# Hybrid stick-breaking attention and SSD layer step with gated per-layer embedding

A Trainium2 kernel in Tile, and a series of changes to it. Each change is traced through the code, then its result is given.

`project` streams weight blocks through `wp`, splits each into a rounded high part and a remainder, and accumulates three matmuls per 128 × 128 piece in PSUM, by default over eight groups of activations. Attention heads, SSD groups and row conversions are Python generators: `start` puts them in `pending`, and `tick`, called once per group in `project` unless `ticks=False`, advances them so that their instructions interleave with the matmuls. After `phase.close()`, the rest of the output projection and the gated embedding run from the pools `wk2` and `ug2`. `to_token_rows` transposes 32 × 32 blocks and stores token-major rows to the DRAM tiles `m_rows` and `t_rows`; `make_base` and `fetch_rows` load them back for the final sums. Dependencies recorded from tile accesses in code order place the semaphores, while `bufs` slots bound how many tiles of a tag are live.

## The inputs

The reference program's inputs, by name, type and shape:

~~~text
x_prompt: float32 [1, 256, 4096]
x_sample: float32 [1, 64, 4096]
cache_k: float32 [1, 1, 128, 16, 128]
cache_v: float32 [1, 1, 128, 16, 128]
state_conv: float32 [1, 1, 3, 4096]
state_ssd: float32 [1, 1, 32, 64, 128]
p_prompt: float32 [1, 1, 256, 256]
p_sample: float32 [1, 1, 64, 256]
norm_pre: float32 [1, 4096]
norm_post: float32 [1, 4096]
w_in: float32 [1, 4096, 14368]
conv_w: float32 [1, 4, 4096]
conv_b: float32 [1, 4096]
dt_bias: float32 [1, 32]
a_log: float32 [1, 32]
d_skip: float32 [1, 32]
sb_norm: float32 [1, 2048]
ssd_norm: float32 [1, 2048]
w_out: float32 [1, 4096, 4096]
w_ple_gate: float32 [1, 4096, 4096]
w_ple_proj: float32 [1, 256, 4096]
ple_norm: float32 [1, 4096]
~~~

## The kernel

This version passes the check below.

~~~python
import math
from contextlib import ExitStack
import concourse.bass as bass
import concourse.tile as tile
from concourse import mybir
from concourse.masks import make_identity
from concourse._compat import with_exitstack
F32 = mybir.dt.float32
F32R = mybir.dt.float32r
AF = mybir.ActivationFunctionType
ALU = mybir.AluOpType
PSUM = bass.MemoryType.PSUM
DRAM = bass.MemoryType.DRAM
P = 128
D = 4096
TP = 256
TS = 64
T = TP + TS
NK = D // P
KG = 4
NG = NK // KG
NCOL = 256
SSDH = 32
EPS = 1e-6
OFF_K, OFF_V, OFF_G = 2048, 4096, 6144
OFF_X, OFF_B, OFF_C, OFF_Z, OFF_DT = 8192, 10240, 11264, 12288, 14336
PLE = 256
WIN = ((0, 128), (128, 256), (192, 320))
XE = 323
XS = 259
WINX = ((0, 128), (128, 256), (195, 323))
MASKED = -(2.0 ** 100)
CLAMP = -87.0
@with_exitstack
def hymba_step(
    ctx: ExitStack, tc: tile.TileContext,
    x_prompt, x_sample, cache_k, cache_v, state_conv, state_ssd, p_prompt, p_sample,
    norm_pre, norm_post, w_in, conv_w, conv_b, dt_bias, a_log, d_skip, sb_norm, ssd_norm,
    w_out, w_ple_gate, w_ple_proj, ple_norm,
    y_prompt, y_sample, k_prompt, v_prompt, conv_prompt, ssd_prompt,
    k_sample, v_sample, conv_sample, ssd_sample,
):
    nc = tc.nc
    V, S, G, PE, SY = nc.vector, nc.scalar, nc.gpsimd, nc.tensor, nc.sync
    const = ctx.enter_context(tc.tile_pool(name="const", bufs=1))
    statp = ctx.enter_context(tc.tile_pool(name="statp", bufs=4))
    actp = ctx.enter_context(tc.tile_pool(name="actp", bufs=NG))
    wp = ctx.enter_context(tc.tile_pool(name="wp", bufs=3))
    ps = ctx.enter_context(tc.tile_pool(name="ps", bufs=4, space=PSUM))
    dram = ctx.enter_context(tc.tile_pool(name="dram", bufs=1, space=DRAM))
    phase = ExitStack()
    const1 = phase.enter_context(tc.tile_pool(name="const1", bufs=1))
    pool = {"wk": phase.enter_context(tc.tile_pool(name="wk1", bufs=1)),
            "ug": phase.enter_context(tc.tile_pool(name="ug1", bufs=4)), "w": 13, "cols": 328}
    S.preload_act_table_set("natural_log_exp_and_others")
    def small(shape=None, dtype=F32):
        return pool["wk"].tile(list(shape or (P, pool["cols"])), dtype, tag="w", name="w", bufs=pool["w"])
    def big(dtype=F32):
        return pool["wk"].tile([P, 512], dtype, tag="b", name="b", bufs=7)
    def nat():
        return pool["wk"].tile([P, 3, P], F32, tag="nat", name="nat", bufs=6)
    def keep(cols=328):
        return pool["wk"].tile([P, cols], F32, tag="keep", name="keep", bufs=8)
    def aux():
        return ps.tile([P, 512], F32, tag="aux", name="aux", bufs=4)
    def group():
        return pool["ug"].tile([P, KG, T], F32, tag="ug", name="ug")
    def stat(shape=(P, T)):
        return statp.tile(list(shape), F32, tag="stat", name="stat")
    ident = const.tile([P, P], F32, name="ident")
    make_identity(nc, ident)
    ones = const.tile([P, P], F32, name="ones")
    V.memset(ones, 1.0)
    ones_r = const1.tile([P, P], F32R, name="ones_r")
    V.tensor_copy(ones_r, ones)
    eps = const.tile([P, 1], F32, name="eps")
    V.memset(eps, EPS)
    tiny = const.tile([P, 1], F32, name="tiny")
    V.memset(tiny, 2.0 ** -62)
    shift = const.tile([P, 1], F32, name="shift")
    V.memset(shift, -62.0 * math.log(2.0))
    gt = const1.tile([P, P], F32, name="gt")
    G.memset(gt, 1.0)
    G.affine_select(out=gt, in_=gt, compare_op=ALU.is_gt, fill=0.0, base=0, pattern=[[-1, P]], channel_multiplier=1)
    stack = const.tile([P, 64], F32, name="stack")
    V.tensor_add(stack, ident[:, 0:64], ident[:, 64:128])
    gt_r = const1.tile([P, P], F32R, name="gt_r")
    V.tensor_copy(gt_r, gt)
    fold = const1.tile([64, 32], F32, name="fold")
    V.tensor_add(fold, ident[0:64, 0:32], ident[0:64, 32:64])
    cap = const1.tile([P, 512], F32, name="cap")
    G.memset(cap, -MASKED)
    for c0, n, base in ((0, 128, 0), (320, 128, 0), (448, 64, 64)):
        G.affine_select(out=cap[:, c0:c0 + n], in_=cap[:, c0:c0 + n], compare_op=ALU.is_gt,
                        fill=MASKED, base=base, pattern=[[1, n]], channel_multiplier=-1)
    G.memset(cap[0:64, 448:512], MASKED)
    le = const1.tile([P, 448], F32, name="le")
    G.memset(le, 1.0)
    for c0, n, base in ((0, 128, 0), (256, 128, 0), (384, 64, 64)):
        G.affine_select(out=le[:, c0:c0 + n], in_=le[:, c0:c0 + n], compare_op=ALU.is_ge,
                        fill=0.0, base=base, pattern=[[1, n]], channel_multiplier=-1)
    G.memset(le[0:64, 384:448], 0.0)
    late = const1.tile([P, 1], F32, name="late")
    G.memset(late, 1.0)
    G.memset(late[0:64, :], 0.0)
    def columns(pool_, parts, name):
        rows = small((P, P))
        r = 0
        for ap in parts:
            n = ap.shape[0]
            SY.dma_start(rows[r:r + n, :], ap)
            r += n
        pt = aux()
        PE.transpose(pt[:, 0:r], rows[0:r, :], ident[0:r, 0:r])
        out = pool_.tile([P, r], F32, name=name)
        V.tensor_copy(out, pt[:, 0:r])
        return out
    def rowsof(ap):
        return ap.rearrange("(t p) -> t p", p=P)
    n_pre = columns(const, [rowsof(norm_pre[0])], "n_pre")
    def weights(src, kg, c0, nk=KG):
        raw = wp.tile([P, nk, NCOL], F32, tag="raw", name="raw", bufs=4)
        SY.dma_start(raw, src[kg * nk * P:(kg + 1) * nk * P, c0:c0 + NCOL].rearrange("(k p) c -> p k c", p=P))
        hi = wp.tile([P, nk, NCOL], F32R, tag="whi", name="whi")
        lo = wp.tile([P, nk, NCOL], F32R, tag="wlo", name="wlo")
        S.copy(hi, raw)
        V.tensor_sub(lo, raw, hi.bitcast(F32))
        return hi, lo
    def three(out, whi, wlo, xhi, xlo, start, stop):
        PE.matmul(out, whi, xhi, start=start, stop=False)
        PE.matmul(out, whi, xlo, start=False, stop=False)
        PE.matmul(out, wlo, xhi, start=False, stop=stop)
    pending = []
    def start(gen, delay=0):
        pending.append([gen, delay])
    def tick():
        for p in list(pending):
            if p[1] > 0:
                p[1] -= 1
                continue
            try:
                p[1] = (next(p[0]) or 1) - 1
            except StopIteration:
                pending.remove(p)
    def drain():
        while pending:
            tick()
    def project(specs, acts, nk=KG, order=range(NG), ticks=True):
        accs = [[ps.tile([P, 512], F32, tag=tag, name="acc", bufs=4)[:, 0:T] for _ in range(2)] for *_, tag in specs]
        ahead = weights(specs[0][0], order[0], specs[0][1], nk)
        for kg in order:
            xhi, xlo = acts(kg)
            for n, ((src, c0, _), acc) in enumerate(zip(specs, accs)):
                if n == 1 and kg != order[-1]:
                    acts(order[order.index(kg) + 1])
                whi, wlo = ahead or weights(src, kg, c0, nk)
                ahead = None
                for f in range(2):
                    for j in range(nk):
                        fs = slice(f * P, (f + 1) * P)
                        three(acc[f], whi[:, j, fs], wlo[:, j, fs], xhi[:, j, :], xlo[:, j, :],
                              kg == order[0] and j == 0, kg == order[-1] and j == nk - 1)
            if ticks:
                tick()
        return accs
    def act_group():
        return (actp.tile([P, KG, T], F32R, tag="ahi", name="ahi"),
                actp.tile([P, KG, T], F32R, tag="alo", name="alo"))
    def rsqrt_mean(out, total, n, shape):
        v, t = stat(shape), stat(shape)
        S.activation(out, total, AF.Ln, scale=1.0 / n, bias=eps)
        V.tensor_scalar(v, total, 1.0 / n, EPS, ALU.mult, ALU.add)
        S.activation(out, out, AF.Exp, scale=-0.5)
        V.tensor_mul(t, out, out)
        V.scalar_tensor_tensor(out=t, in0=t, scalar=-0.5, in1=v, op0=ALU.mult, op1=ALU.mult)
        V.scalar_tensor_tensor(out=out, in0=t, scalar=1.5, in1=out, op0=ALU.add, op1=ALU.mult)
    def factor_of(sqs, n):
        r = stat()
        pt = aux()
        for i, sq in enumerate(sqs):
            PE.matmul(pt[:, 0:T], ones, sq, start=i == 0, stop=i == len(sqs) - 1)
        rsqrt_mean(r, pt[:, 0:T], n, (P, T))
        return r
    def square(sq, t, soon):
        if soon:
            S.activation(sq, t, AF.Square)
        else:
            G.tensor_mul(sq, t, t)
    class Squares:
        def __init__(self, count):
            self.count, self.n, self.sum, self.apart = count, 0, stat(), []
        def add(self, make):
            soon = self.n >= self.count - 2
            if self.n == 0:
                make(self.sum, soon)
            else:
                sq = small()[:, 0:T]
                make(sq, soon)
                if self.n < self.count - 1:
                    G.tensor_add(self.sum, self.sum, sq)
                else:
                    self.apart.append(sq)
            self.n += 1
        def parts(self):
            return [self.sum] + self.apart
    xt_dram = dram.tile([P, NK, T], F32, name="xt_dram")
    u_dram = dram.tile([P, 16, T], F32, name="u_dram")
    m_rows = dram.tile([T, D], F32, name="m_rows")
    t_rows = dram.tile([T, D], F32, name="t_rows")
    ssq = const1.tile([P, 3, NG], F32, name="ssq")
    G.memset(ssq, 1.0)
    h_groups = []
    def load_h(g):
        if g < len(h_groups):
            return h_groups[g]
        cs = slice(g * KG * P, (g + 1) * KG * P)
        xs = []
        for w in range(3):
            n = 64 if w == 2 else P
            x = big()
            SY.dma_start(x[0:n, :], x_sample[0][:, cs] if w == 2 else x_prompt[0][w * P:(w + 1) * P, cs])
            xs.append(x)
        xr = group()
        ahi, alo = act_group()
        for j in range(KG):
            kt = g * KG + j
            js = slice(j * P, (j + 1) * P)
            pt = aux()
            PE.transpose(pt[:, 0:128], xs[0][:, js], ident)
            PE.transpose(pt[:, 128:256], xs[1][:, js], ident)
            PE.transpose(pt[:, 256:320], xs[2][0:TS, js], ident[0:TS, 0:TS])
            if j % 2:
                S.copy(xr[:, j, :], pt[:, 0:T])
            else:
                V.tensor_copy(xr[:, j, :], pt[:, 0:T])
            S.activation(ahi[:, j, :], xr[:, j, :], AF.Copy, scale=n_pre[:, kt:kt + 1])
            V.scalar_tensor_tensor(out=alo[:, j, :], in0=xr[:, j, :], scalar=n_pre[:, kt:kt + 1],
                                   in1=ahi[:, j, :].bitcast(F32), op0=ALU.mult, op1=ALU.subtract)
        SY.dma_start(xt_dram[:, g * KG:(g + 1) * KG, :], xr)
        for w in range(3):
            n = 64 if w == 2 else P
            S.activation(xs[w][0:n, :], xs[w][0:n, :], AF.Square, accum_out=ssq[0:n, w, g:g + 1])
        h_groups.append((ahi, alo))
        if g == NG - 1:
            token_factors()
        return h_groups[g]
    rx = const1.tile([P, T], F32, name="rx")
    def token_factors():
        rxn, tot = (const1.tile([P, 3], F32, name=n) for n in ("rxn", "tot"))
        V.reduce_sum(tot, ssq, axis=mybir.AxisListType.X)
        rsqrt_mean(rxn, tot, D, (P, 3))
        pt = aux()
        for w, (a, b) in enumerate(((0, 128), (128, 256), (256, 320))):
            n = b - a
            diag = small((P, P))
            V.tensor_scalar_mul(diag[0:n, 0:n], ident[0:n, 0:n], rxn[0:n, w:w + 1])
            PE.matmul(pt[:, a:b], ones[0:n, :], diag[0:n, 0:n], start=True, stop=True)
        V.tensor_copy(rx, pt[:, 0:T])
    qkv0 = project([(w_in[0], 0, "acc"), (w_in[0], OFF_K, "acc"), (w_in[0], OFF_V, "aux")], load_h)
    vec1 = columns(const, [rowsof(norm_post[0]), rowsof(ple_norm[0]), rowsof(conv_b[0])], "vec1")
    n_post, n_ple, cvb = (vec1[:, i * 32:(i + 1) * 32] for i in range(3))
    vec2 = columns(const1, [rowsof(sb_norm[0]), rowsof(ssd_norm[0])]
                   + [rowsof(state_conv[0, 0, j]) for j in range(3)], "vec2")
    n_sb, n_ssd = vec2[:, 0:16], vec2[:, 16:32]
    vec3 = columns(const1, [rowsof(conv_w[0, j]) for j in range(4)], "vec3")
    def gate_in(g):
        e = small()[:, 0:g.shape[-1]]
        V.tensor_scalar_max(e, g, CLAMP)
        return e
    def gate_out(es, vals, outs):
        rs = [small()[:, 0:e.shape[-1]] for e in es]
        for e in es:
            S.activation(e, e, AF.Exp, scale=-1.0)
        for e, r in zip(es, rs):
            S.activation(r, e, AF.Ln, scale=2.0 ** -62, bias=tiny)
        for r in rs:
            S.activation(r, r, AF.Exp, scale=-1.0, bias=shift)
        for e, r in zip(es, rs):
            V.scalar_tensor_tensor(out=e, in0=e, scalar=1.0, in1=r, op0=ALU.add, op1=ALU.mult)
        for e, r in zip(es, rs):
            V.scalar_tensor_tensor(out=r, in0=e, scalar=2.0, in1=r, op0=ALU.subtract, op1=ALU.mult)
        for r, val, out in zip(rs, vals, outs):
            V.scalar_tensor_tensor(out=out, in0=r, scalar=-1.0, in1=val, op0=ALU.mult, op1=ALU.mult)
    def silu(g):
        gate_out([gate_in(g)], [g], [g])
    u_groups = [None] * 8
    usq = [Squares(16), None]
    def put_u(i, ap_mul):
        if i % KG == 0:
            u_groups[i // KG] = group()
        if i == 16:
            usq[1] = Squares(16)
        u = u_groups[i // KG][:, i % KG, :]
        ap_mul(u)
        usq[i // 16].add(lambda sq, soon: square(sq, u, soon))
        if i >= 16 and i % KG == KG - 1:
            SY.dma_start(u_dram[:, i - 16 - KG + 1:i - 16 + 1, :], u_groups[i // KG])
    def to_rows(t, h, dst_p, dst_s, n):
        yield 1
        pt = aux()
        for w, (a, b) in enumerate(WIN):
            PE.transpose(pt[:, w * P:(w + 1) * P], t[:, a:b], ident)
        S.copy(n, pt[:, 0:3 * P].rearrange("p (w d) -> p w d", w=3))
        SY.dma_start(dst_p[0, 0].rearrange("(w p) h d -> p w h d", p=P)[:, :, h, :], n[:, 0:2, :])
        SY.dma_start(dst_s[0, 0, :, h, :], n[64:128, 2, :])
    def heads(ip):
        c0 = ip * NCOL
        hs = (ip * 2, ip * 2 + 1)
        qs, kts, vns, gss = [], [], [], []
        if ip == 0:
            q_accs, k_accs, v_accs = qkv0
        else:
            (q_accs,) = project([(w_in[0], c0, "acc")], load_h)
        for acc in q_accs:
            q = small()[:, 0:T]
            V.scalar_tensor_tensor(out=q, in0=acc, scalar=float(P) ** -0.5, in1=rx, op0=ALU.mult, op1=ALU.mult)
            qs.append(q)
        if ip:
            (k_accs,) = project([(w_in[0], OFF_K + c0, "acc")], load_h)
        for i, acc in enumerate(k_accs):
            t = small()[:, 0:T]
            V.tensor_mul(t, acc, rx)
            kts.append(t)
            start(to_rows(t, hs[i], k_prompt, k_sample, nat()), i)
        cks, cvs = [], []
        for h in hs:
            ck, cv = keep(P), keep(P)
            SY.dma_start(ck, cache_k[0, 0, :, h, :])
            SY.dma_start(cv, cache_v[0, 0, :, h, :])
            cks.append(ck)
            cvs.append(cv)
        if ip:
            (v_accs,) = project([(w_in[0], OFF_V + c0, "acc")], load_h)
        for i, acc in enumerate(v_accs):
            t = small()[:, 0:T]
            V.tensor_mul(t, acc, rx)
            vns.append(nat())
            start(to_rows(t, hs[i], v_prompt, v_sample, vns[i]), 2 * i)
            start(stick(hs[i], i, qs[i], kts[i], vns[i], cks[i], cvs[i], gss), 4 * i)
        if ip == 7:
            start(premix())
        for acc in project([(w_in[0], OFF_G + c0, "acc")], load_h)[0]:
            gr = small()[:, 0:T]
            V.tensor_mul(gr, acc, rx)
            silu(gr)
            gss.append(gr)
    def stick(h, i, q, k, vn, ck, cv, gss):
        pt = aux()
        PE.transpose(pt[:, 0:P], ck, ident)
        ckt = keep(P)
        S.copy(ckt, pt[:, 0:P])
        yield 1
        z = aux()
        PE.matmul(z[:, 0:256], k[:, 0:128], q[:, 0:256], start=True, stop=True)
        PE.matmul(z[:, 256:320], ckt, q[:, 256:320], start=True, stop=True)
        PE.matmul(z[:, 320:448], k[:, 128:256], q[:, 128:256], start=True, stop=True)
        PE.matmul(z[:, 448:512], k[:, 192:320], q[:, 256:320], start=True, stop=True)
        zm, l, sp = big(), big(), big()
        V.tensor_tensor(out=zm, in0=z, in1=cap, op=ALU.min)
        S.activation(l, zm, AF.Abs)
        S.activation(l, l, AF.Exp, scale=-1.0)
        S.activation(l, l, AF.Ln, bias=1.0)
        V.scalar_tensor_tensor(out=sp, in0=zm, scalar=0.0, in1=l, op0=ALU.max, op1=ALU.add)
        V.scalar_tensor_tensor(out=zm, in0=zm, scalar=0.0, in1=l, op0=ALU.min, op1=ALU.subtract)
        hi, lo = big(F32R), big(F32R)
        S.copy(hi, sp)
        V.tensor_sub(lo, sp, hi.bitcast(F32))
        yield 2
        later = aux()
        PE.matmul(later, gt_r, hi, start=True, stop=False)
        PE.matmul(later[:, 128:320], ones_r, hi[:, 320:512], start=False, stop=False)
        PE.matmul(later, gt_r, lo, start=False, stop=False)
        PE.matmul(later[:, 128:320], ones_r, lo[:, 320:512], start=False, stop=True)
        V.tensor_sub(zm, zm, later)
        S.activation(sp, zm, AF.Exp)
        yield 1
        while len(gss) <= i:
            yield 1
        o = aux()
        PE.matmul(o[:, 0:256], vn[:, 0, :], sp[:, 0:256], start=True, stop=False)
        PE.matmul(o[:, 128:256], vn[:, 1, :], sp[:, 320:448], start=False, stop=True)
        PE.matmul(o[:, 256:320], cv, sp[:, 256:320], start=True, stop=False)
        PE.matmul(o[:, 256:320], vn[:, 2, :], sp[:, 448:512], start=False, stop=True)
        put_u(h, lambda u: V.tensor_mul(u, o[:, 0:T], gss[i]))
    dt = const1.tile([P, 3, SSDH], F32, name="dt")
    dta = const1.tile([P, 3, SSDH], F32, name="dta")
    dend = const1.tile([P, 3, SSDH], F32, name="dend")
    dtah = const1.tile([P, 3, SSDH], F32R, name="dtah")
    dtal = const1.tile([P, 3, SSDH], F32R, name="dtal")
    bd = const1.tile([P, 16], F32, name="bd")
    dsk = const1.tile([P, 16], F32, name="dsk")
    ctail = const1.tile([P, 6, 32], F32, name="ctail")
    def steps():
        dtb = small((P, SSDH))
        SY.dma_start(dtb, dt_bias[0:1, :].broadcast_to([P, SSDH]))
        al = small((P, SSDH))
        SY.dma_start(al, a_log[0:1, :].broadcast_to([P, SSDH]))
        S.activation(al, al, AF.Exp)
        dpair = d_skip[0].rearrange("(u h) -> h u", h=2)
        for half in range(2):
            SY.dma_start(dsk[half * 64:(half + 1) * 64, :], dpair[half:half + 1, :].broadcast_to([64, 16]))
        dt_acc = aux()[:, 0:T]
        for kg in range(NG):
            part = small((P, KG, SSDH))
            SY.dma_start(part, w_in[0][kg * KG * P:(kg + 1) * KG * P,
                                       OFF_DT:OFF_DT + SSDH].rearrange("(k p) c -> p k c", p=P))
            hl = big(F32R).rearrange("p (k c) -> p k c", k=KG)
            G.memset(hl[:, :, 64:128].bitcast(F32), 0.0)
            S.copy(hl[:, :, 0:32], part)
            V.tensor_sub(hl[:, :, 32:64], part, hl[:, :, 0:32].bitcast(F32))
            yield 1
            for j in range(KG):
                for i, x in enumerate(load_h(kg)):
                    PE.matmul(dt_acc, hl[:, j, :], x[:, j, :], start=kg == j == i == 0,
                              stop=kg == NG - 1 and j == KG - 1 and i == 1)
        both = small()[0:64, 0:T]
        V.tensor_mul(both, dt_acc[0:64, :], rx[0:64, :])
        yield 1
        pt = aux()
        acc = pt[:, 0:3 * SSDH].rearrange("p (w h) -> p w h", w=3)
        for w, (a, b) in enumerate(WIN):
            PE.matmul(acc[:, w, :], both[:, a:b], fold, start=True, stop=True)
        r = small()[:, 0:96]
        r3 = r.rearrange("p (w h) -> p w h", w=3)
        V.tensor_add(r3, acc, dtb.unsqueeze(1).broadcast_to([P, 3, SSDH]))
        e, s, s2, p = (small()[:, 0:96] for _ in range(4))
        S.activation(e, r, AF.Abs)
        S.activation(e, e, AF.Exp, scale=-1.0)
        V.tensor_scalar_add(s, e, 2.0)
        V.reciprocal(s, s)
        V.tensor_mul(s, s, e)
        V.tensor_mul(s2, s, s)
        V.tensor_scalar(p, s2, 2.0 / 17, 2.0 / 15, ALU.mult, ALU.add)
        for d in (13, 11, 9, 7, 5, 3, 1):
            V.tensor_mul(p, p, s2)
            V.tensor_scalar_add(p, p, 2.0 / d)
        V.tensor_mul(p, p, s)
        dt2 = dt.rearrange("p w h -> p (w h)")
        V.scalar_tensor_tensor(out=dt2, in0=r, scalar=0.0, in1=p, op0=ALU.max, op1=ALU.add)
        V.tensor_scalar_mul(dt[:, 2, :], dt[:, 2, :], late)
        for w in range(3):
            V.scalar_tensor_tensor(out=dta[:, w, :], in0=dt[:, w, :], scalar=-1.0, in1=al,
                                   op0=ALU.mult, op1=ALU.mult)
        S.copy(dtah, dta)
        V.tensor_sub(dtal, dta, dtah.bitcast(F32))
        yield 3
        pt = aux()
        acc = pt[:, 0:3 * SSDH].rearrange("p (w h) -> p w h", w=3)
        PE.matmul(acc[:, 0, :], gt, dta[:, 0, :], start=True, stop=False)
        PE.matmul(acc[:, 0, :], ones, dta[:, 1, :], start=False, stop=True)
        PE.matmul(acc[:, 1:3, :], gt, dta[:, 1:3, :], start=True, stop=True)
        S.activation(dend, acc, AF.Exp)
        pt = aux()
        d2 = dta[:, 2, :].rearrange("p (u h) -> p u h", h=2)
        for half in range(2):
            PE.matmul(pt[half * 64:(half + 1) * 64, 0:16], ones[:, 0:64], d2[:, :, half], start=True, stop=True)
        S.activation(bd, pt[:, 0:16], AF.Exp)
    def conv(acc, ct, out):
        ext = small()
        G.memset(ext[:, 0:3], 0.0)
        G.tensor_copy(ext[:, 259:262], vec2[:, 32:128].rearrange("p (j t) -> p j t", t=32)[:, :, ct])
        V.tensor_mul(ext[:, 3:259], acc[:, 0:256], rx[:, 0:256])
        V.tensor_mul(ext[:, 262:326], acc[:, 256:320], rx[:, 256:320])
        G.tensor_copy(ctail[:, 0:3, ct], ext[:, 256:259])
        G.tensor_copy(ctail[:, 3:6, ct], ext[:, 323:326])
        c = small()[:, 0:XE]
        V.tensor_scalar(c, ext[:, 0:XE], vec3[:, ct:ct + 1], cvb[:, ct:ct + 1], ALU.mult, ALU.add)
        for j in range(1, 4):
            V.scalar_tensor_tensor(out=c, in0=ext[:, j:j + XE], scalar=vec3[:, j * 32 + ct:j * 32 + ct + 1],
                                   in1=c, op0=ALU.mult, op1=ALU.add)
        gate_out([gate_in(c)], [c], [out])
    def natural(src):
        pt = aux()
        for w, (a, b) in enumerate(WINX):
            PE.transpose(pt[:, w * P:(w + 1) * P], src[:, a:b], ident)
        return pt[:, 0:3 * P].rearrange("p (w d) -> p w d", w=3)
    def ssd_pair(gp):
        bcs = []
        for off, ct0 in ((OFF_B, 16), (OFF_C, 24)):
            for i, acc in enumerate(project([(w_in[0], off + gp * NCOL, "acc")], load_h)[0]):
                t = keep()
                conv(acc, ct0 + gp * 2 + i, t[:, 0:XE])
                bcs.append(t)
        made = [{}, {}]
        for i in range(2):
            start(group_prep(gp * 2 + i, bcs[i], bcs[2 + i], made[i]), 4 * i)
        for i in range(2):
            ssd_group(gp * 2 + i, made[i])
    def group_prep(g, bt, ct, made):
        h0 = small((P, 2, P))
        SY.dma_start(h0, state_ssd[0, 0].rearrange("(u a) p n -> (a p) u n", a=2)[:, g * 2:g * 2 + 2, :])
        yield 1
        bn = nat()
        S.copy(bn, natural(bt))
        yield 1
        pt = aux()
        for i in range(2):
            PE.transpose(pt[:, i * P:(i + 1) * P], h0[:, i, :], ident)
        h0t = small((P, 2, P))
        S.copy(h0t, pt[:, 0:256].rearrange("p (u n) -> p u n", u=2))
        yield 1
        pt = aux()
        PE.matmul(pt[:, 0:256], bt[:, 0:128], ct[:, 0:256], start=True, stop=True)
        PE.matmul(pt[:, 256:384], bt[:, 128:256], ct[:, 128:256], start=True, stop=True)
        PE.matmul(pt[:, 384:448], bt[:, 195:323], ct[:, XS:XE], start=True, stop=True)
        cb = big()
        V.tensor_mul(cb[:, 0:448], pt[:, 0:448], le)
        G.tensor_copy(cb[:, 448:512], ct[:, XS:XE])
        made.update(h0=h0, h0t=h0t, bn=bn, cb=cb)
    def ssd_group(g, made):
        ys, zs = {}, []
        for i, acc in enumerate(project([(w_in[0], OFF_X + g * NCOL, "acc")], load_h)[0]):
            t = keep()
            conv(acc, g * 2 + i, t[:, 0:XE])
            start(ssd_heads(g * 2 + i, i, t, made, ys), 2 + 2 * i)
        for i, acc in enumerate(project([(w_in[0], OFF_Z + g * NCOL, "acc")], load_h)[0]):
            z = small()[:, 0:T]
            V.tensor_mul(z, acc, rx)
            silu(z)
            zs.append(z)
        start(put_units(g, ys, zs))
    def put_units(g, ys, zs):
        for i in range(2):
            while i not in ys:
                yield 1
            put_u(16 + g * 2 + i, lambda u: V.tensor_mul(u, ys[i], zs[i]))
    def ssd_heads(u, i, xt, made, ys):
        while not made:
            yield 1
        cb, bn, h0, h0t = made["cb"], made["bn"], made["h0"][:, i, :], made["h0t"][:, i, :]
        xn = natural(xt)
        hs = slice(2 * u, 2 * u + 2)
        xdt, xde = nat(), nat()
        for w in range(3):
            def wide(t):
                return t[:, w, hs].unsqueeze(2).broadcast_to([P, 2, 64])
            def split(t):
                return t[:, w, :].rearrange("p (h d) -> p h d", h=2)
            V.tensor_mul(split(xdt), split(xn), wide(dt))
            V.tensor_mul(split(xde), split(xdt), wide(dend))
        wts = []
        for half in range(2):
            h = 2 * u + half
            gh, gl = big(F32R), big(F32R)
            for out, part in ((gh, dtah), (gl, dtal)):
                for c0, c1, w in ((0, 256, 0), (256, 384, 1), (384, 448, 2)):
                    V.tensor_scalar_mul(out[:, c0:c1], le[:, c0:c1], part[:, w, h:h + 1].bitcast(F32))
            yield 1
            if half == 0:
                st = aux()
                PE.matmul(st[:, 0:P], xde[:, 0, :], bn[:, 0, :], start=True, stop=False)
                PE.matmul(st[:, 0:P], xde[:, 1, :], bn[:, 1, :], start=False, stop=True)
                PE.matmul(st[:, P:2 * P], xde[:, 2, :], bn[:, 2, :], start=True, stop=True)
                so = small((P, 2, P))
                S.copy(so[:, 0, :], st[:, 0:P])
                V.scalar_tensor_tensor(out=so[:, 1, :], in0=h0, scalar=bd[:, u:u + 1], in1=st[:, P:2 * P],
                                       op0=ALU.mult, op1=ALU.add)
                for k, dst in enumerate((ssd_prompt, ssd_sample)):
                    SY.dma_start(dst[0, 0].rearrange("(u a) p n -> (a p) u n", a=2)[:, u, :], so[:, k, :])
            df = aux()
            PE.matmul(df[:, 0:448], gt_r, gh[:, 0:448], start=True, stop=False)
            PE.matmul(df[:, 0:448], gt_r, gl[:, 0:448], start=False, stop=False)
            PE.matmul(df[:, 128:256], ones_r, gh[:, 256:384], start=False, stop=False)
            PE.matmul(df[:, 128:256], ones_r, gl[:, 256:384], start=False, stop=True)
            PE.matmul(df[:, 448:512], ones_r, gh[:, 384:448], start=True, stop=False)
            PE.matmul(df[:, 448:512], ones_r, gl[:, 384:448], start=False, stop=True)
            wt = big()
            S.activation(wt, df, AF.Exp)
            V.tensor_mul(wt, wt, cb)
            wts.append(wt)
        yield 1
        y = aux()
        for half, wt in enumerate(wts):
            ph = slice(half * 64, half * 64 + 64)
            PE.matmul(y[ph, 0:256], xdt[:, 0, ph], wt[:, 0:256], start=True, stop=False)
            PE.matmul(y[ph, 128:256], xdt[:, 1, ph], wt[:, 256:384], start=False, stop=True)
            PE.matmul(y[ph, 256:320], xdt[:, 2, ph], wt[:, 384:448], start=True, stop=False)
            PE.matmul(y[ph, 256:320], h0t[:, ph], wt[:, 448:512], start=False, stop=True)
        out = small()[:, 0:T]
        for a, b, xo in ((0, 256, 0), (256, 320, XS)):
            V.scalar_tensor_tensor(out=out[:, a:b], in0=xt[:, xo:xo + b - a], scalar=dsk[:, u:u + 1],
                                   in1=y[:, a:b], op0=ALU.mult, op1=ALU.add)
        ys[i] = out
    factors = {}
    def ssd_factor():
        while usq[1].n < 16:
            yield 1
        yield 4
        factors["ssd"] = factor_of(usq[1].parts(), 2048)
    start(steps())
    heads(0)
    for gp in range(4):
        ssd_pair(gp)
    start(ssd_factor())
    def conv_tails():
        yield 1
        for i, dst in enumerate((conv_prompt, conv_sample)):
            pt = aux()
            PE.transpose(pt[0:96, 0:P], ctail[:, 3 * i:3 * i + 3, :].rearrange("p j t -> p (j t)"), ident)
            co = small()[0:96, 0:P]
            S.copy(co, pt[0:96, 0:P])
            SY.dma_start(dst[0, 0].rearrange("j (t p) -> (j t) p", p=P), co)
    start(conv_tails())
    mixed = (4, 5, 6, 7, 0, 1, 2, 3)
    m_parts = {}
    u_rows = {}
    def fetch_u(g):
        if 4 <= g < NG and g not in u_rows:
            u_rows[g] = [nat().rearrange("p w d -> p (w d)")[:, 0:T] for _ in range(KG)]
            for j, u in enumerate(u_rows[g]):
                SY.dma_start(u, u_dram[:, g * KG + j - 16, :])
    def load_mix(g):
        if g in m_parts:
            return m_parts[g]
        if g == 0:
            drain()
            factors["sb"] = factor_of(usq[0].parts(), 2048)
        fetch_u(g)
        ahi, alo = act_group()
        for j in range(KG):
            i = g * KG + j
            if i < 16:
                u, nw, r = u_groups[g][:, j, :], n_sb[:, i:i + 1], factors["sb"]
            else:
                u, nw, r = u_rows[g][j], n_ssd[:, i - 16:i - 15], factors["ssd"]
            V.scalar_tensor_tensor(out=u, in0=u, scalar=nw, in1=r, op0=ALU.mult, op1=ALU.mult)
            S.copy(ahi[:, j, :], u)
            V.tensor_sub(alo[:, j, :], u, ahi[:, j, :].bitcast(F32))
        m_parts[g] = (ahi, alo)
        fetch_u(g + 1)
        return m_parts[g]
    def premix():
        fetch_u(mixed[0])
        yield 4
        for g in mixed[:2]:
            load_mix(g)
            yield 2
    for ip in range(1, 8):
        heads(ip)
    m_joint = project([(w_out[0], 0, "acc"), (w_out[0], NCOL, "acc"), (w_out[0], 2 * NCOL, "aux")], load_mix, order=mixed)
    phase.close()
    pool["wk"] = ctx.enter_context(tc.tile_pool(name="wk2", bufs=1))
    pool["ug"] = ctx.enter_context(tc.tile_pool(name="ug2", bufs=NG))
    pool["w"], pool["cols"] = 10, T
    def two(dtype=F32, bufs=4):
        return pool["wk"].tile([P, 2, T], dtype, tag="two", name="two", bufs=bufs)
    phi, plo = (pool["wk"].tile([P, 2, T], F32R, tag="pl", name="pl", bufs=2) for _ in range(2))
    def load_p():
        pa = two()[:, :, 0:PLE]
        SY.dma_start(pa, p_prompt[0, 0].rearrange("(w p) c -> p w c", p=P))
        pb = two()[0:TS, 0, 0:PLE]
        SY.dma_start(pb, p_sample[0, 0])
        yield 6
        for j in range(2):
            js = slice(j * P, (j + 1) * P)
            pt = aux()
            PE.transpose(pt[:, 0:128], pa[:, 0, js], ident)
            PE.transpose(pt[:, 128:256], pa[:, 1, js], ident)
            PE.transpose(pt[:, 256:320], pb[:, js], ident[0:TS, 0:TS])
            S.copy(phi[:, j, :], pt[:, 0:T])
            V.tensor_sub(plo[:, j, :], pt[:, 0:T], phi[:, j, :].bitcast(F32))
    start(load_p())
    m_groups = []
    msq = Squares(NK)
    def to_token_rows(fp, src, dst):
        t = two()
        for k in range(2):
            V.transpose(out=t[:, k, :], in_=src[:, k, :])
        yield 2
        for k in range(2):
            for a in range(4):
                f0 = fp * NCOL + k * P + 32 * a
                SY.dma_start(dst[:, f0:f0 + 32].rearrange("(b i) j -> i b j", i=32),
                             t[32 * a:32 * a + 32, k, :].rearrange("p (b j) -> p b j", j=32))
    def put_m(f, acc):
        if f % KG == 0:
            m_groups.append(group())
        msq.add(lambda sq, _: S.activation(sq, acc, AF.Square))
        S.activation(m_groups[-1][:, f % KG, :], acc, AF.Copy, scale=n_post[:, f:f + 1])
    for fp in range(16):
        accs = m_joint[fp] if fp < 3 else project([(w_out[0], fp * NCOL, "acc")], load_mix, order=mixed)[0]
        for i, acc in enumerate(accs):
            put_m(fp * 2 + i, acc)
        start(to_token_rows(fp, m_groups[-1][:, fp % 2 * 2:fp % 2 * 2 + 2, :], m_rows), 1)
    embedded = []
    def embed():
        fp = len(embedded)
        (accs,) = project([(w_ple_proj[0], fp * NCOL, "aux")], lambda kg: (phi, plo), nk=2, order=(0,), ticks=False)
        e = pool["wk"].tile([P, 2, T], F32, tag="e", name="e", bufs=5)
        for i, acc in enumerate(accs):
            S.copy(e[:, i, :], acc)
        embedded.append([e[:, 0, :], e[:, 1, :]])
    embed()
    r_m = factor_of(msq.parts(), D)
    for _ in range(4):
        embed()
    x_parts = []
    def load_x2(g):
        if g < len(x_parts):
            return x_parts[g]
        ahi, alo = act_group()
        mg = m_groups[g]
        for j in range(KG):
            if j % 2 == 0:
                xt = two()
                SY.dma_start(xt, xt_dram[:, g * KG + j:g * KG + j + 2, :])
            m = mg[:, j, :]
            V.tensor_mul(m, m, r_m)
            (G if j % 2 else V).tensor_add(m, m, xt[:, j % 2, :])
            S.copy(ahi[:, j, :], m)
            V.tensor_sub(alo[:, j, :], m, ahi[:, j, :].bitcast(F32))
        x_parts.append((ahi, alo))
        return x_parts[g]
    gsq = Squares(NK)
    def put_pair(fp, gates, es):
        t = two()
        gate_out(gates, es, gates)
        for i, s in enumerate(gates):
            gsq.add(lambda sq, soon: square(sq, s, soon))
        for i, s in enumerate(gates):
            S.activation(t[:, i, :], s, AF.Copy, scale=n_ple[:, fp * 2 + i:fp * 2 + i + 1])
        start(to_token_rows(fp, t, t_rows), 1)
    joint = project([(w_ple_gate[0], 0, "acc"), (w_ple_gate[0], NCOL, "acc"), (w_ple_gate[0], 2 * NCOL, "aux")], load_x2)
    base, late_rows = [], []
    def load_rows(t, prompt, sample, g, ws=(0, 1, 2), to=None):
        cs = slice(g * 512, (g + 1) * 512)
        for w in ws:
            c0, n = w * 512 if to is None else to, 256 if w == 2 else 512
            SY.dma_start(t[:, c0:c0 + n], sample[:, cs].rearrange("t (u c) -> u t c", u=2) if w == 2
                         else prompt[w * P:(w + 1) * P, cs])
    def add_scaled(out, w, rows, factors):
        c0, n = w * 512, 256 if w == 2 else 512
        V.scalar_tensor_tensor(out=out[:, c0:c0 + n], in0=rows[:, 0:n], scalar=factors[:, w:w + 1],
                               in1=out[:, c0:c0 + n], op0=ALU.mult, op1=ALU.add)
    def rows_tile(make):
        return make.rearrange("p k t -> p (k t)")
    def make_base():
        r_tok = const.tile([P, 3], F32, name="r_tok")
        for w in range(3):
            n = 64 if w == 2 else P
            d = small((P, n))
            V.tensor_mul(d, r_m[:, w * P:w * P + n], stack if w == 2 else ident)
            V.reduce_sum(r_tok[:, w:w + 1], d, axis=mybir.AxisListType.X)
        yield 1
        for g in range(NG):
            t = rows_tile(group())
            load_rows(t, x_prompt[0], x_sample[0], g)
            for w in range(3):
                mt = rows_tile(two())
                load_rows(mt, m_rows[0:TP], m_rows[TP:T], g, (w,), 0)
                yield 2
                add_scaled(t, w, mt, r_tok)
            base.append(t)
    def fetch_rows():
        yield 4
        for g in range(NG - 1):
            late_rows.append(rows_tile(actp.tile([P, KG, T], F32, tag=("ahi", "alo")[g % 2], name="rows")))
            load_rows(late_rows[-1], t_rows[0:TP], t_rows[TP:T], g)
            if g % 2:
                yield 1
    def put_joint():
        for fp in range(3):
            put_pair(fp, joint[fp], embedded[fp])
            yield 1
            embed()
            yield 1
    joint = [[gate_in(acc) for acc in accs] for accs in joint]
    start(put_joint())
    start(make_base(), 2)
    for fp in range(3, 16):
        if fp == 15:
            start(fetch_rows(), 1)
        (accs,) = project([(w_ple_gate[0], fp * NCOL, "acc")], load_x2)
        put_pair(fp, [gate_in(acc) for acc in accs], embedded[fp])
        if fp + 5 < 16:
            embed()
    drain()
    late_rows.append(rows_tile(actp.tile([P, KG, T], F32, tag="alo", name="rows")))
    load_rows(late_rows[-1], t_rows[0:TP], t_rows[TP:T], NG - 1)
    r_g = const.tile([P, 3], F32, name="r_g")
    total, last = gsq.parts()
    pt = aux()
    for w, (a, b) in enumerate(((0, 128), (128, 256), (256, 320))):
        for half in range(2 if w == 2 else 1):
            rows = pt[half * 64:half * 64 + b - a, w:w + 1]
            PE.matmul(rows, total[:, a:b], ones[:, 0:1], start=True, stop=False)
            PE.matmul(rows, last[:, a:b], ones[:, 0:1], start=False, stop=True)
    rsqrt_mean(r_g, pt[:, 0:3], D, (P, 3))
    for g, (t, y) in enumerate(zip(late_rows, base)):
        cs = slice(g * 512, (g + 1) * 512)
        for w in range(3):
            add_scaled(y, w, t[:, w * 512:], r_g)
        SY.dma_start(y_prompt[0][:, cs].rearrange("(w p) c -> p w c", p=P),
                     y[:, 0:1024].rearrange("p (w c) -> p w c", w=2))
        S.dma_start(y_sample[0][:, cs].rearrange("t (u c) -> u t c", u=2), y[:, 1024:1280])
_INS = ['x_prompt', 'x_sample', 'cache_k', 'cache_v', 'state_conv', 'state_ssd', 'p_prompt', 'p_sample',
        'norm_pre', 'norm_post', 'w_in', 'conv_w', 'conv_b', 'dt_bias', 'a_log', 'd_skip', 'sb_norm', 'ssd_norm',
        'w_out', 'w_ple_gate', 'w_ple_proj', 'ple_norm']
_OUTS = [((1, 256, 4096), 'float32'), ((1, 64, 4096), 'float32'),
         ((1, 1, 256, 16, 128), 'float32'), ((1, 1, 256, 16, 128), 'float32'),
         ((1, 1, 3, 4096), 'float32'), ((1, 1, 32, 64, 128), 'float32'),
         ((1, 1, 64, 16, 128), 'float32'), ((1, 1, 64, 16, 128), 'float32'),
         ((1, 1, 3, 4096), 'float32'), ((1, 1, 32, 64, 128), 'float32')]
def kernel(**inputs):
    import numpy as _np
    import concourse.bacc as _bacc
    import concourse.tile as _tile
    from concourse import mybir as _mybir
    from concourse.bass_utils import run_bass_kernel_spmd as _run
    nc = _bacc.Bacc("TRN2", target_bir_lowering=False, num_devices=1)
    arrays, args = {}, []
    for name in _INS:
        a = _np.ascontiguousarray(inputs[name])
        arrays[f"in_{name}_dram"] = a
        args.append(nc.dram_tensor(f"in_{name}_dram", a.shape, _mybir.dt.from_np(a.dtype), kind="ExternalInput").ap())
    for i, (shape, dtype) in enumerate(_OUTS):
        dt = _mybir.dt.from_np(_np.dtype(dtype))
        args.append(nc.dram_tensor(f"out_{i}_dram", shape, dt, kind="ExternalOutput").ap())
    with _tile.TileContext(nc) as tc:
        hymba_step(tc, *args)
    r = _run(nc, [arrays], core_ids=[0])
    return tuple(r.results[0][f"out_{i}_dram"] for i in range(len(_OUTS)))
~~~

## The check

Each version is built for the chip and then run in the instruction-level simulator with its race detector on. The run must end, and the outputs must be finite and agree with the reference within bounds. A version can fail by a data race (a PSUM bank conflict among them), a semaphore race, a deadlock, NaN or inf, wrong values, a read of memory that it has not written, or a refusal by the build. The simulator fills memory that was never written with NaN and refuses most reads of bytes that still belong to an earlier tile. Tile gives a tile its slot at its first write; tiles of one tag take their slots in the order in which the code first writes them, while other ready work may be reordered; a deadlock over slots is found when the kernel is built.

## Change 1, to the kernel above

~~~diff
--- before.py
+++ after.py
@@ -726,8 +726,11 @@
         cs = slice(g * 512, (g + 1) * 512)
         for w in ws:
             c0, n = w * 512 if to is None else to, 256 if w == 2 else 512
-            SY.dma_start(t[:, c0:c0 + n], sample[:, cs].rearrange("t (u c) -> u t c", u=2) if w == 2
-                         else prompt[w * P:(w + 1) * P, cs])
+            if w < 2:
+                SY.dma_start(t[:, c0:c0 + n], prompt[w * P:(w + 1) * P, cs])
+                continue
+            for u in range(2):
+                SY.dma_start(t[u * TS:(u + 1) * TS, c0:c0 + n], sample[:, g * 512 + u * n:g * 512 + (u + 1) * n])
     def add_scaled(out, w, rows, factors):
         c0, n = w * 512, 256 if w == 2 else 512
         V.scalar_tensor_tensor(out=out[:, c0:c0 + n], in0=rows[:, 0:n], scalar=factors[:, w:w + 1],
~~~

In `load_rows`, the single load of the sample rows for `w == 2`, which used a rearranged source, becomes two loads, one per 64-partition half of `t`. Two things are to be checked: whether each half `t[u * TS:(u + 1) * TS, c0:c0 + n]` receives the same tokens and columns as before, and whether `add_scaled`, which reads all 128 partitions, is ordered after both loads.

With `TS = 64` and `n = 256` for `w == 2`, the old source `"t (u c) -> u t c"` put column `g * 512 + u * 256 + c` of token t on partition `u * 64 + t`. The new loop sends `sample[:, g * 512 + u * n:g * 512 + (u + 1) * n]`, 64 rows by 256 columns, to partitions 0–63 for u = 0 and 64–127 for u = 1. Token, column and partition agree for all 128 × 256 elements. `c0` is still 1024, or 0 through `to`.

`add_scaled` for w = 2 reads `rows[:, 0:n]` on all 128 partitions, bytes written by both loads. Dependencies are recorded per access, so the add has a read-after-write edge to each load and waits for both completions. Issue on one queue alone would not order them: the Trainium skill, "DMA: Bandwidth & Descriptors", states that only the completion semaphore does.

In `make_base`, the u = 0 load is the first write of that `mt` and takes its slot; the u = 1 load fills the other partitions of the same slot.

Verdict: it passes the check.

Result: the version passed the check.

## Change 2, to the kernel above

~~~diff
--- before.py
+++ after.py
@@ -681,7 +681,7 @@
         accs = m_joint[fp] if fp < 3 else project([(w_out[0], fp * NCOL, "acc")], load_mix, order=mixed)[0]
         for i, acc in enumerate(accs):
             put_m(fp * 2 + i, acc)
-        start(to_token_rows(fp, m_groups[-1][:, fp % 2 * 2:fp % 2 * 2 + 2, :], m_rows), 1)
+        to_token_rows(fp, m_groups[-1][:, fp % 2 * 2:fp % 2 * 2 + 2, :], m_rows)
     embedded = []
     def embed():
         fp = len(embedded)
@@ -769,7 +769,7 @@
     start(make_base(), 2)
     for fp in range(3, 16):
         if fp == 15:
-            start(fetch_rows(), 1)
+            start(fetch_rows())
         (accs,) = project([(w_ple_gate[0], fp * NCOL, "acc")], load_x2)
         put_pair(fp, [gate_in(acc) for acc in accs], embedded[fp])
         if fp + 5 < 16:
@@ -786,6 +786,7 @@
             PE.matmul(rows, total[:, a:b], ones[:, 0:1], start=True, stop=False)
             PE.matmul(rows, last[:, a:b], ones[:, 0:1], start=False, stop=True)
     rsqrt_mean(r_g, pt[:, 0:3], D, (P, 3))
+    drain()
     for g, (t, y) in enumerate(zip(late_rows, base)):
         cs = slice(g * 512, (g + 1) * 512)
         for w in range(3):
~~~

The call to `to_token_rows` for `m_rows` is no longer wrapped in `start`, `fetch_rows` is started without a delay, and a second `drain()` precedes the output loop. Two things are to be checked: whether `fetch_rows` loads each group of `t_rows` only after its columns are written, and whether every column of `m_rows` is written before `make_base` loads it.

At `fp == 15` the generator enters `pending` with delay 0, and `project` ticks eight times. Tick 1 runs to `yield 4`, ticks 2 to 4 count down, ticks 5, 6 and 7 load groups 0–1, 2–3 and 4–5, and tick 8 loads group 6. Group 6 holds the columns of pairs 12 and 13. Pair 13, started with delay 1, issues its stores at tick 4 of the `fp` 14 project. Group 7 is loaded after the first `drain()`, which finishes pair 15. The `t_rows` loads hold.

`to_token_rows` contains `yield 2`, so a call only builds a generator; its body runs when `tick` calls `next` on an entry of `pending`. The changed line discards that generator in all sixteen iterations, and the stores to `m_rows` stand in that body. Its 4096 columns stay unwritten.

`make_base` still loads `m_rows[0:TP]`, first 128 rows by 512 columns for g = 0, w = 0. That memory is NaN in the simulator, and `add_scaled` would carry it into `base`.

Verdict: it produces NaN or inf.

Result: the version produced NaN or inf.

~~~text
NonfiniteError: m_rows_135 has 65536 nan elements, 100%
~~~

## Change 3, to the kernel above

~~~diff
--- before.py
+++ after.py
@@ -641,7 +641,7 @@
     phase.close()
     pool["wk"] = ctx.enter_context(tc.tile_pool(name="wk2", bufs=1))
     pool["ug"] = ctx.enter_context(tc.tile_pool(name="ug2", bufs=NG))
-    pool["w"], pool["cols"] = 10, T
+    pool["w"], pool["cols"] = 7, T
     def two(dtype=F32, bufs=4):
         return pool["wk"].tile([P, 2, T], dtype, tag="two", name="two", bufs=bufs)
     phi, plo = (pool["wk"].tile([P, 2, T], F32R, tag="pl", name="pl", bufs=2) for _ in range(2))
@@ -666,8 +666,6 @@
         t = two()
         for k in range(2):
             V.transpose(out=t[:, k, :], in_=src[:, k, :])
-        yield 2
-        for k in range(2):
             for a in range(4):
                 f0 = fp * NCOL + k * P + 32 * a
                 SY.dma_start(dst[:, f0:f0 + 32].rearrange("(b i) j -> i b j", i=32),
@@ -681,7 +679,7 @@
         accs = m_joint[fp] if fp < 3 else project([(w_out[0], fp * NCOL, "acc")], load_mix, order=mixed)[0]
         for i, acc in enumerate(accs):
             put_m(fp * 2 + i, acc)
-        start(to_token_rows(fp, m_groups[-1][:, fp % 2 * 2:fp % 2 * 2 + 2, :], m_rows), 1)
+        to_token_rows(fp, m_groups[-1][:, fp % 2 * 2:fp % 2 * 2 + 2, :], m_rows)
     embedded = []
     def embed():
         fp = len(embedded)
@@ -719,19 +717,17 @@
             gsq.add(lambda sq, soon: square(sq, s, soon))
         for i, s in enumerate(gates):
             S.activation(t[:, i, :], s, AF.Copy, scale=n_ple[:, fp * 2 + i:fp * 2 + i + 1])
-        start(to_token_rows(fp, t, t_rows), 1)
+        to_token_rows(fp, t, t_rows)
     joint = project([(w_ple_gate[0], 0, "acc"), (w_ple_gate[0], NCOL, "acc"), (w_ple_gate[0], 2 * NCOL, "aux")], load_x2)
     base, late_rows = [], []
-    def load_rows(t, prompt, sample, g, ws=(0, 1, 2), to=None):
-        cs = slice(g * 512, (g + 1) * 512)
-        for w in ws:
-            c0, n = w * 512 if to is None else to, 256 if w == 2 else 512
-            SY.dma_start(t[:, c0:c0 + n], sample[:, cs].rearrange("t (u c) -> u t c", u=2) if w == 2
-                         else prompt[w * P:(w + 1) * P, cs])
-    def add_scaled(out, w, rows, factors):
-        c0, n = w * 512, 256 if w == 2 else 512
-        V.scalar_tensor_tensor(out=out[:, c0:c0 + n], in0=rows[:, 0:n], scalar=factors[:, w:w + 1],
-                               in1=out[:, c0:c0 + n], op0=ALU.mult, op1=ALU.add)
+    def load_rows(t, prompt, sample, g):
+        SY.dma_start(t[:, 0:1024].rearrange("p (w c) -> p w c", w=2),
+                     prompt[:, g * 512:(g + 1) * 512].rearrange("(w p) c -> p w c", p=P))
+        SY.dma_start(t[:, 1024:1280], sample[:, g * 512:(g + 1) * 512].rearrange("t (u c) -> u t c", u=2))
+    def add_scaled(out, rows, factors):
+        for c0, c1, w in ((0, 512, 0), (512, 1024, 1), (1024, 1280, 2)):
+            V.scalar_tensor_tensor(out=out[:, c0:c1], in0=rows[:, c0:c1], scalar=factors[:, w:w + 1],
+                                   in1=out[:, c0:c1], op0=ALU.mult, op1=ALU.add)
     def rows_tile(make):
         return make.rearrange("p k t -> p (k t)")
     def make_base():
@@ -743,21 +739,18 @@
             V.reduce_sum(r_tok[:, w:w + 1], d, axis=mybir.AxisListType.X)
         yield 1
         for g in range(NG):
-            t = rows_tile(group())
+            t, mt = rows_tile(group()), rows_tile(pool["wk"].tile([P, KG, T], F32, tag="mt", name="mt", bufs=1))
             load_rows(t, x_prompt[0], x_sample[0], g)
-            for w in range(3):
-                mt = rows_tile(two())
-                load_rows(mt, m_rows[0:TP], m_rows[TP:T], g, (w,), 0)
-                yield 2
-                add_scaled(t, w, mt, r_tok)
+            load_rows(mt, m_rows[0:TP], m_rows[TP:T], g)
+            yield 8
+            add_scaled(t, mt, r_tok)
             base.append(t)
+            yield 2
     def fetch_rows():
-        yield 4
         for g in range(NG - 1):
-            late_rows.append(rows_tile(actp.tile([P, KG, T], F32, tag=("ahi", "alo")[g % 2], name="rows")))
+            late_rows.append(rows_tile(actp.tile([P, KG, T], F32, tag="ahi", name="rows")))
             load_rows(late_rows[-1], t_rows[0:TP], t_rows[TP:T], g)
-            if g % 2:
-                yield 1
+            yield 1
     def put_joint():
         for fp in range(3):
             put_pair(fp, joint[fp], embedded[fp])
@@ -769,13 +762,12 @@
     start(make_base(), 2)
     for fp in range(3, 16):
         if fp == 15:
-            start(fetch_rows(), 1)
+            start(fetch_rows())
         (accs,) = project([(w_ple_gate[0], fp * NCOL, "acc")], load_x2)
         put_pair(fp, [gate_in(acc) for acc in accs], embedded[fp])
         if fp + 5 < 16:
             embed()
-    drain()
-    late_rows.append(rows_tile(actp.tile([P, KG, T], F32, tag="alo", name="rows")))
+    late_rows.append(rows_tile(actp.tile([P, KG, T], F32, tag="ahi", name="rows")))
     load_rows(late_rows[-1], t_rows[0:TP], t_rows[TP:T], NG - 1)
     r_g = const.tile([P, 3], F32, name="r_g")
     total, last = gsq.parts()
@@ -786,10 +778,10 @@
             PE.matmul(rows, total[:, a:b], ones[:, 0:1], start=True, stop=False)
             PE.matmul(rows, last[:, a:b], ones[:, 0:1], start=False, stop=True)
     rsqrt_mean(r_g, pt[:, 0:3], D, (P, 3))
+    drain()
     for g, (t, y) in enumerate(zip(late_rows, base)):
         cs = slice(g * 512, (g + 1) * 512)
-        for w in range(3):
-            add_scaled(y, w, t[:, w * 512:], r_g)
+        add_scaled(y, t, r_g)
         SY.dma_start(y_prompt[0][:, cs].rearrange("(w p) c -> p w c", p=P),
                      y[:, 0:1024].rearrange("p (w c) -> p w c", w=2))
         S.dma_start(y_sample[0][:, cs].rearrange("t (u c) -> u t c", u=2), y[:, 1024:1280])
~~~

`to_token_rows` becomes a plain function called directly, `make_base` loads whole groups through a new `mt` tile, tag `w` shrinks to seven slots, late rows all take tag `ahi`, and `drain()` moves later. Two things are to be checked: whether `wk2` with `mt` fits in SBUF beside the other open pools, and whether seven `w` slots suffice for the `joint` gates plus the temporaries of `gate_out`.

After `phase.close()` the open SBUF pools are `const`, `statp`, `actp`, `wp`, `wk2` and `ug2`. In bytes per partition, `statp` takes 4 × 1280 = 5120, `actp` 2 × 8 × 5120 = 81920, `wp` 10 × 4096 = 40960, and `const` at least 1828, together 129828.

`wk2` now takes `w` 7 × 1280 = 8960, `two` 10240, `pl` 5120, `e` 12800 and `mt` 5120, in all 42240. `ug2` asks for 8 × 5120 = 40960. The sum is 213028. The Trainium skill, "SBUF — State Buffer", leaves about 208 KiB, about 212,800 bytes, and padding of the narrow `const` tiles only adds. The three `w` slots gave back 3840 bytes and `mt` took 5120, so `ug2`, opened last, does not fit and the build stops.

The `joint` pairs hold six `w` slots and the first `r` of `gate_out` takes the seventh. The second `r` waits, but the first one's chain reads only its own `e`, `r` and `val`, so it ends and returns the slot. That place closes no circle; the pools decide.

Verdict: the build refuses it.

Result: the version was refused by the build.

~~~text
ValueError: Not enough space for pool "ug2" with 40 kb per partition, max_allocated=0 in MemoryType.SB. There was 39.6875 kb per partition left
  Pool allocated at kernel.py:643
  line 812, in kernel: hymba_step(tc, *args)
~~~

## Change 4, to the kernel above

~~~diff
--- before.py
+++ after.py
@@ -774,8 +774,7 @@
         put_pair(fp, [gate_in(acc) for acc in accs], embedded[fp])
         if fp + 5 < 16:
             embed()
-    drain()
-    late_rows.append(rows_tile(actp.tile([P, KG, T], F32, tag="alo", name="rows")))
+    late_rows.append(rows_tile(actp.tile([P, KG, T], F32, tag="ahi", name="rows")))
     load_rows(late_rows[-1], t_rows[0:TP], t_rows[TP:T], NG - 1)
     r_g = const.tile([P, 3], F32, name="r_g")
     total, last = gsq.parts()
~~~

The `drain()` after the gate loop is removed, and the last late-rows tile takes tag `ahi` instead of `alo`. Two things are to be checked: whether an `ahi` slot is free for that tile when its load first writes it, and whether every generator in `pending`, including `fetch_rows` and the last `to_token_rows`, has finished before `load_rows` reads group `NG - 1` of `t_rows`.

`actp` has eight `ahi` slots, filled by the `x_parts` tiles, whose last readers are the matmuls of the `fp` 15 project. `fetch_rows`, started with delay 1, meets `yield 4` at tick 2 and loads groups 0–1, 2–3 and 4–5 at ticks 6, 7 and 8. Groups 0, 2 and 4 take `ahi`. The new tile is the fourth and follows every `x_parts` reader in the code, so a slot is free.

Group `NG - 1` covers columns 3584–4095, pairs 14 and 15. Pair 14 issues its stores at tick 4 of the `fp` 15 project. Pair 15 enters `pending` in the last `put_pair`, after tick 8, and the remaining lines go straight to `load_rows`, the matmuls and the output loop without calling `tick`. Columns 3840–4095 stay unwritten, so half of each 512-column load is NaN.

A second fault is that `fetch_rows` never reaches group 6, so `late_rows` has seven entries and `zip` drops the last output group. The load comes before that loop and is met first.

Verdict: it produces NaN or inf.

Result: the version produced NaN or inf.

~~~text
NonfiniteError: t_rows_136 has 32768 nan elements, 50%
~~~

## Change 5, to the kernel above

~~~diff
--- before.py
+++ after.py
@@ -666,8 +666,6 @@
         t = two()
         for k in range(2):
             V.transpose(out=t[:, k, :], in_=src[:, k, :])
-        yield 2
-        for k in range(2):
             for a in range(4):
                 f0 = fp * NCOL + k * P + 32 * a
                 SY.dma_start(dst[:, f0:f0 + 32].rearrange("(b i) j -> i b j", i=32),
@@ -681,7 +679,7 @@
         accs = m_joint[fp] if fp < 3 else project([(w_out[0], fp * NCOL, "acc")], load_mix, order=mixed)[0]
         for i, acc in enumerate(accs):
             put_m(fp * 2 + i, acc)
-        start(to_token_rows(fp, m_groups[-1][:, fp % 2 * 2:fp % 2 * 2 + 2, :], m_rows), 1)
+        to_token_rows(fp, m_groups[-1][:, fp % 2 * 2:fp % 2 * 2 + 2, :], m_rows)
     embedded = []
     def embed():
         fp = len(embedded)
@@ -719,7 +717,7 @@
             gsq.add(lambda sq, soon: square(sq, s, soon))
         for i, s in enumerate(gates):
             S.activation(t[:, i, :], s, AF.Copy, scale=n_ple[:, fp * 2 + i:fp * 2 + i + 1])
-        start(to_token_rows(fp, t, t_rows), 1)
+        to_token_rows(fp, t, t_rows)
     joint = project([(w_ple_gate[0], 0, "acc"), (w_ple_gate[0], NCOL, "acc"), (w_ple_gate[0], 2 * NCOL, "aux")], load_x2)
     base, late_rows = [], []
     def load_rows(t, prompt, sample, g, ws=(0, 1, 2), to=None):
@@ -769,13 +767,12 @@
     start(make_base(), 2)
     for fp in range(3, 16):
         if fp == 15:
-            start(fetch_rows(), 1)
+            start(fetch_rows())
         (accs,) = project([(w_ple_gate[0], fp * NCOL, "acc")], load_x2)
         put_pair(fp, [gate_in(acc) for acc in accs], embedded[fp])
         if fp + 5 < 16:
             embed()
-    drain()
-    late_rows.append(rows_tile(actp.tile([P, KG, T], F32, tag="alo", name="rows")))
+    late_rows.append(rows_tile(actp.tile([P, KG, T], F32, tag="ahi", name="rows")))
     load_rows(late_rows[-1], t_rows[0:TP], t_rows[TP:T], NG - 1)
     r_g = const.tile([P, 3], F32, name="r_g")
     total, last = gsq.parts()
@@ -786,6 +783,7 @@
             PE.matmul(rows, total[:, a:b], ones[:, 0:1], start=True, stop=False)
             PE.matmul(rows, last[:, a:b], ones[:, 0:1], start=False, stop=True)
     rsqrt_mean(r_g, pt[:, 0:3], D, (P, 3))
+    drain()
     for g, (t, y) in enumerate(zip(late_rows, base)):
         cs = slice(g * 512, (g + 1) * 512)
         for w in range(3):
~~~

`to_token_rows` loses its `yield` and is called directly, `fetch_rows` starts without a delay, the last late-rows tile takes tag `ahi`, and `drain()` moves to just before the output loop. Two things are to be checked: whether `fetch_rows` has appended all seven of its groups to `late_rows` before the eighth is appended, and whether all columns of `m_rows` and `t_rows` are written before `load_rows` reads them.

`fetch_rows` starts with delay 0, and the `fp` 15 project ticks eight times. Tick 1 runs to `yield 4`, ticks 2 to 4 count down, ticks 5, 6 and 7 append groups 0–1, 2–3 and 4–5, and tick 8 appends group 6 and ends the generator. The eighth tile is appended after that project, so `late_rows[g]` holds group g. Groups 0, 2, 4, 6 and 7 take five of the eight `ahi` slots, each after matmuls that finish with an `x_parts` tile.

`to_token_rows` has no `yield` left, so each call issues its two transposes and eight stores at once. Sixteen calls cover all 4096 columns of `m_rows` before `make_base` is started. In `t_rows`, pairs 0–2 come from `put_joint` at ticks 1, 3 and 5 of the `fp` 3 project, pairs 3–13 precede the `fp` 14 project, and pairs 14 and 15 precede the final `load_rows`.

Recorded read-after-write dependencies make each load wait for those stores. `drain()` still precedes `zip(late_rows, base)`, so `base` is complete.

Verdict: it passes the check.

Result: the version passed the check.

## Change 6, on top of change 5

~~~diff
--- before.py
+++ after.py
@@ -750,12 +750,10 @@
                 add_scaled(t, w, mt, r_tok)
             base.append(t)
     def fetch_rows():
-        yield 4
         for g in range(NG - 1):
-            late_rows.append(rows_tile(actp.tile([P, KG, T], F32, tag=("ahi", "alo")[g % 2], name="rows")))
+            late_rows.append(rows_tile(actp.tile([P, KG, T], F32, tag="ahi", name="rows")))
             load_rows(late_rows[-1], t_rows[0:TP], t_rows[TP:T], g)
-            if g % 2:
-                yield 1
+            yield 1
     def put_joint():
         for fp in range(3):
             put_pair(fp, joint[fp], embedded[fp])
~~~

`fetch_rows` drops its initial wait, takes every row tile from tag `ahi`, and yields after each group. Two things are to be checked: whether each new `ahi` tile can get a slot whose `x_parts` tile has no reader later in the last `project`, and whether the `t_rows` columns of each group are written before the now earlier `load_rows` reads them.

`fetch_rows` now loads group g at tick g + 1 of the `fp` 15 project, for g = 0 to 6, and tick 8 ends it. `tick()` stands after the matmuls of its `kg`, so at tick g + 1 the last readers of `x_parts` groups 0 to g are already in the code: g + 1 released `ahi` slots for g + 1 row tiles. The eighth row tile follows the project, after the matmuls on `x_parts[7]`. Eight tiles meet eight slots. A load that waits for its slot waits for matmuls that read only `x_parts` and weights, never a row tile, so no circle forms.

`to_token_rows` in the version it starts from stores when called. Group g needs pairs 2g and 2g + 1. Pairs 0–2 are stored by `put_joint` during the `fp` 3 project and pairs 3–13 by `put_pair` before the `fp` 14 project begins. Tick 7, the last to load, needs pairs 12 and 13.

Group 7 is loaded after `put_pair` for 15. The recorded dependence on `t_rows` holds each load until its stores complete.

Verdict: it passes the check.

Result: the version passed the check.
